# A change to a kernel

A Trainium2 kernel in raw Bass. Each change is traced through the code before it is run; then its result is given, and at the end why.

## The inputs

From the reference program:

~~~python
D_MODEL = 1024
BATCH = 1
SEQ = 512
DEPTH = 1
D_MIX = D_MODEL
D_A = D_MIX // 2
D_B = D_MIX - D_A
HEAD_A = 64
G_A = D_A // HEAD_A
HEAD_B = 64
H_B = D_B // HEAD_B
CHUNK = 128
DECAY_RANK = 64
ICLR_RANK = 64
LN_EPS = 1e-5
GN_EPS = 64e-5
ALPHA = (2 * DEPTH) ** 0.25
BETA = (8 * DEPTH) ** -0.25
N_COLS_A = 3 * D_A
N_COLS_B = 4 * D_B + DECAY_RANK + ICLR_RANK
N_COLS = N_COLS_A + N_COLS_B
DEPTH_2 = 2
N_MIXERS = 2
N_MLA = (DEPTH_2 + 1) // 2
N_HGRN = DEPTH_2 // 2
MLA_HEADS = 8
MLA_Q_LORA = 512
MLA_KV_LORA = 256
MLA_NOPE = 128
MLA_ROPE = 64
MLA_V = 128
ROPE_BASE = 10000.0
ATTN_BLOCK = 128
HGRN_HEADS = 8
HGRN_DK = D_MODEL // HGRN_HEADS
HGRN_DV = D_MODEL // HGRN_HEADS
HGRN_CHUNK = 32
D_FF = 4 * D_MODEL
EPS = 1e-6
_drawn_inputs = setup_inputs
def setup_inputs(seed=0):
    out = dict(first_inputs(seed))
    for name, value in second_inputs(seed + 1).items():
        if name != "x":
            out[name + "_2"] = value
    return out
def setup_inputs(seed=0):
    import zlib
    import numpy as np
    out = dict(_drawn_inputs(seed))
    spreads = {}
    factors = {'ln_v_g': 7.281,
     'ln_v_b': 28.845,
     'gn_g': 4.516,
     'gn_b': 3.895,
     'hgrn_lb_logits_2': 8.0,
     'b_spatial': 3.641}
    for name, (base, spread) in spreads.items():
        noise = np.random.default_rng([zlib.crc32(name.encode()), seed]).standard_normal(out[name].shape)
        drawn = base * np.exp(spread * noise) if base else spread * noise
        out[name] = __import__('jax').numpy.asarray(drawn.astype(out[name].dtype))
    for name, factor in factors.items():
        out[name] = (out[name] * factor).astype(out[name].dtype)
    return out
~~~

## The kernel

This version passes the check below. Parts that the changes do not touch are left out, as marked.

~~~python
from contextlib import ExitStack
import numpy as np
import concourse.bass as bass
from concourse import mybir
F32 = mybir.dt.float32
F32R = mybir.dt.float32r
I32 = mybir.dt.int32
ALU = mybir.AluOpType
ACT = mybir.ActivationFunctionType
AX = mybir.AxisListType.X
P = 128
def block_kernel(nc, x, c, w_ada, b_ada, w_in, mu_b, ln_v_g, ln_v_b, w_spatial, b_spatial, w0, w_up, a0, a_up,
# ... lines 13 to 16 left out
    KT = D // P
# ... lines 18 to 25 left out
    NQ = FF // D
    HEADS = 8
    NOPE, ROPE = 128, 64
    QL = mla_q_norm.shape[1] // P
    KVL = mla_kv_norm.shape[1] // P
    VGRP = 2
# ... lines 32 to 34 left out
    SCALE = float(NOPE + ROPE) ** -0.5
    NEG = -3.0e38
    ctx = ExitStack()
    with ctx:
# ... lines 39 to 46 left out
        WR = at("w_raw", 0, [P, 2, 8, P])
# ... lines 48 to 50 left out
        AH = at("act_high", 40, [P, KT, T], F32R)
        AL = at("act_low", 56, [P, KT, T], F32R)
# ... lines 53 to 55 left out
        TMP = [at(f"tmp{n}", 120 + 2 * n, [P, T]) for n in range(6)]
# ... lines 57 to 103 left out
        S = at("state", 113.25, [P, JA, CH])
# ... lines 105 to 126 left out
        CQ = at("latents", 141, [P, QL + KVL, T])
        CQH = at("latents_high", 153, [P, QL + KVL, T], F32R)
        CQL = at("latents_low", 165, [P, QL + KVL, T], F32R)
# ... lines 130 to 132 left out
        QR = [at(f"q_rope{n}", (179, 141)[n], [P, T]) for n in range(2)]
# ... lines 134 to 184 left out
        PB = [ctx.enter_context(nc.psum_tensor(f"bank{n}", [P, 512], F32)) for n in range(8)]
        rows, col_of = [], {}
        for name, src, n in (("gains", norm_gains.rearrange("l a (k p) -> (l a k) p", p=P), 8 * KT),
# ... lines 188 to 199 left out
                             ("q_norm", mla_q_norm.rearrange("l (k p) -> (l k) p", p=P), QL),
                             ("kv_norm", mla_kv_norm.rearrange("l (k p) -> (l k) p", p=P), KVL),
# ... lines 202 to 217 left out
        H0 = I0 + QL + KVL + 1
        N0 = H0 + VGRP
        V0 = N0 + 5 * HEADS // 2
        F0 = V0 + KT
# ... lines 222 to 225 left out
        USE = {"in": 0, "out": 1, "mla": 2, "mla_o": 3, 0: 4, 1: 6, "hgrn_o": 8, 2: 9}
# ... lines 227 to 248 left out
        w_loaded = [sem("w_loaded0"), sem("w_loaded1")]
        w_hi, w_lo = sem("w_hi"), sem("w_lo")
        job_done = sem("job_done")
# ... lines 252 to 257 left out
        free = {n: sem("free_" + n) for n in ("a", "b", "o", "mi", "h", "mo", "f0", "g", "go", "f1")}
# ... lines 259 to 282 left out
        kr_ready = sem("kr_ready")
        cq_hi, cqh_ready, cq_lo = sem("cq_normed"), sem("cq_high"), sem("cq_low")
        lb_diff, lb_exp = sem("lb_diff"), sem("lb_exp")
        h_q, h_r, h_s, h_mx, h_exp, h_pn, h_pt, h_ptr, h_o, h_or = (
            sem("h_q"), sem("h_r"), sem("h_s"), sem("h_mx"), sem("h_exp"), sem("h_pn"), sem("h_pt"), sem("h_ptr"),
            sem("h_o"), sem("h_or"))
        mx_out, resid_ready = sem("mx_out"), sem("resid_ready")
        m_relu, m_hid, m_hidlo = sem("m_relu"), sem("m_hid"), sem("m_hidlo")
        nm_dev, pre_sq, gained = sem("nm_dev"), sem("pre_sq"), sem("gained")
        f_up, f_dn = [sem("free_up0"), sem("free_up1")], [sem("free_dn0"), sem("free_dn1")]
        g_vt, g_vc = sem("g_vt"), sem("g_vc")
        g_sig, g_gate, g_f, g_ln, g_diff, g_exp, g_ops, g_sc, g_at, g_kt, g_inc, g_st, g_out, g_sq, g_ss, g_sd, g_fin = (
            sem("g_" + n) for n in ("sig", "gate", "f", "ln", "diff", "exp", "ops", "sc", "at", "kt", "inc", "st", "out",
                                    "sq", "ss", "sd", "fin"))
        half_done = sem("half_done")
        hf_sum, hf_stat, hf_dev, hf_diag, hf_rep = (sem("hf_" + n) for n in ("sum", "stat", "dev", "diag", "rep"))
        out_h = sem("out_h")
# ... lines 300 to 308 stand in the diff
        def loads(c):
            return c // 2 + 1 + sum(1 for d in DOUBLE if d <= c and d % 2 == c % 2)
        def mla_pipeline(step):
            step(0, None)
            for n in range(1, HEADS):
                step(n, n - 1)
            step(None, HEADS - 1)
        def add_tile_squares(engine, use, src=M):
            for k in range(1, KT):
                engine.wait_ge(pre_sq, use * KT + k + 1)
                engine.tensor_tensor(SQA[:, :], (src[:, 0, :] if k == 1 else SQA[:, :]), src[:, k, :], ALU.add)
                engine.drain()
# ... lines 321 to 325 left out
        LAT = [QL + k for k in range(KVL)] + list(range(QL))
# ... lines 327 to 343 left out
        uq_v = mla_w_uq[0].rearrange("(k p) n -> p k n", p=P)
# ... lines 345 to 352 left out
        def _(sp):
            sp.dma_start(CSIL[:, 0:KT], c.rearrange("a (p j) -> (a p) j", j=KT)).then_inc(c_loaded, 16)
            for n in range(6):
                if n >= 2:
                    sp.wait_ge(ada_part, n - 1)
                if n == 4:
                    for j in range(2):
                        sp.dma_start(WR[:, j, :, :], w_in_v[:, :, j * P:(j + 1) * P]).then_inc(w_loaded[j], 16)
                sp.dma_start(ADA[:, n % 2], ada_v[:, :, n * T:(n + 1) * T]).then_inc(ada_loaded[n % 2], 16)
            def load(c0, src, r=0, kt=8, m=P):
                if c0 >= 2:
                    sp.wait_ge(w_lo, c0 - 1 + r)
                sp.dma_start(WR[:, c0 % 2, 0:kt, 0:m], src).then_inc(w_loaded[c0 % 2], 16)
            with sp.Fori(1, B0 // 2) as i:
                for s in range(2):
                    load(A0 + 2 + s, w_in_v[:, :, bass.ds(i * 2 * P + s * P, P)], (i - 1) * 2)
            for n, m in enumerate(MIXES):
                load(B0 + n, w_in_v[:, :, (B0 + m) * P:(B0 + m + 1) * P])
            with sp.Fori(0, KT // 2) as i:
                for s in range(2):
                    load(O0 + s, w_out_v[:, :, bass.ds(i * 2 * P + s * P, P)], i * 2)
            for j in range(QL + KVL):
                load(I0 + j, mla_in_v[:, :, LAT[j] * P:(LAT[j] + 1) * P])
            load(H0 - 1, mla_in_v[:, :, (QL + KVL) * P:(QL + KVL) * P + ROPE], m=ROPE)
            for g in range(VGRP):
                sp.wait_ge(w_lo, H0 + g - 1)
                for k in range(KVL):
# ... lines 380 to 393 stand in the diff
                    load(V0 + s, mla_o_v[:, :, bass.ds(i * 2 * P + s * P, P)], i * 2)
            def load_mlp(l, j0):
                with sp.Fori(0, NQ) as q:
                    with sp.Fori(0, KT // 2) as i:
                        for s in range(2):
                            load(j0 + s, w1_v[l][:, :, bass.ds(q * D + i * 2 * P + s * P, P)], q * 2 * KT + i * 2)
                    with sp.Fori(0, KT // 2) as i:
                        for s in range(2):
                            load(j0 + KT + s, w2_v[l][:, bass.ds(q * KT, KT), bass.ds(i * 2 * P + s * P, P)],
                                 q * 2 * KT + i * 2)
            load_mlp(0, F0)
            with sp.Fori(1, HEADS + 1) as h1:
                for j, part in enumerate((1, 0, 2, 3)):
                    load(G0 + j, hg_in_v[:, :, bass.ds(h1 * P + (part * D - P), P)], h1 * 4 - 4)
            with sp.Fori(0, KT // 2) as i:
# ... lines 409 to 412 left out
            for h in range(2):
                for a in range(2):
                    sp.wait_ge((out_h, out_r)[a], HALF_T * (h + 1))
                    sp.dma_start(out_v[:, HALF_T * h:HALF_T * (h + 1), a * T:(a + 1) * T],
                                 OTOK[:, HALF_T * h:HALF_T * (h + 1), a * T:(a + 1) * T]).then_inc(stored, 16)
            sp.wait_ge(stored, 64)
        @block.gpsimd
        def _(gp):
# ... lines 421 to 462 left out
            def low(c0, r=0, kt=8, m=P):
                gp.wait_ge(w_hi, c0 + 1 + r)
                gp.tensor_tensor(WL[:, c0 % 2, 0:kt, 0:m], WR[:, c0 % 2, 0:kt, 0:m],
                                 WH[:, c0 % 2, 0:kt, 0:m].bitcast(F32), ALU.subtract).then_inc(w_lo, 1)
# ... lines 467 to 472 left out
            def low_x(c, c0):
                wh, wl = weights(c, c0)
                gp.wait_ge(w_hi, c + 1)
                gp.tensor_tensor(wl[:, :, :], WR[:, c % 2, :, :], wh[:, :, :].bitcast(F32), ALU.subtract)\
                    .then_inc(w_lo, 1)
# ... lines 478 to 503 left out
            with gp.Fori(0, B0 // 2) as i:
                for s in range(2):
                    low(s, i * 2)
            low(B0)
            low(B0 + 1)
            low(B0 + 2)
# ... lines 510 to 522 left out
            low(B0 + 3)
            gp.drain()
            for half in range(2):
# ... lines 526 to 535 left out
                low(B0 + 4 + half)
                gp.drain()
            gp.tensor_tensor(MSKSD[:, :], MSKS[:, :], MSKD[:, :], ALU.mult).then_inc(const_pool, 1)
            for c in range(B0 + 6, O0):
                low(c)
            with gp.Fori(0, KT // 2) as i:
                for s in range(2):
                    low(O0 + s, i * 2)
            gp.memset(CMASK[:, :], 0.0)
            gp.drain()
            gp.affine_select(out=CMASK[:, :], in_=CMASK[:, :], compare_op=ALU.is_ge, fill=NEG, base=0,
                             pattern=[[-1, P]], channel_multiplier=1).then_inc(const_pool, 1)
            for j in range(QL + KVL):
                low(I0 + j)
                if j == 1:
                    low_of_gained(0, "mla")
# ... lines 552 to 560 stand in the diff
                with gp.Fori(0, KT // 2 - 1) as i:
                    for s in range(2):
                        low(c0 + s, i * 2)
            def low_mlp(c0, i0=2):
                with gp.Fori(i0, NQ * KT - 1) as i:
                    for s in range(2):
                        low(c0 + s, i * 2)
            low_mixer_out(V0)
            boundary(0, V0)
            low(F0 + 4)
            gp.memset(TG[0][:, :], 1.0)
            gp.memset(HRST[:, :], 1.0)
            gp.memset(AT[:, :, :], 0.0)
            low(F0 + 5)
# ... lines 575 to 579 left out
            low(F0 + 6)
# ... lines 581 to 583 left out
            low(F0 + 7)
# ... lines 585 to 590 left out
            with gp.Fori(2, HEADS * 2) as i:
                for s in range(2):
                    low(G0 + s, i * 2)
# ... lines 594 to 599 left out
        def _(pe):
            def job(c0, r, fr, n, kt=8, m=P, hi=AH, lo=AL, k0=0, token_major=False, ready=None, bank=None):
                s = c0 % 2
                bank = bank or PB[s]
                pe.wait_ge(w_lo, c0 + 1 + r)
                pe.wait_ge(fr, n)
                if not token_major:
                    for k in range(kt):
                        if ready is not None:
                            pe.wait_ge(ready[0], ready[1] + k + 1)
                        for w, a in ((WH, hi), (WH, lo), (WL, hi)):
                            mm = pe.matmul(bank[0:m, :], w[:, s, k, 0:m], a[:, k0 + k, :],
                                           start=(k == 0 and w is WH and a is hi), stop=(k == kt - 1 and w is WL))
                else:
                    for t in range(TT):
                        for k in range(kt):
                            for w, a in ((WH, hi), (WH, lo), (WL, hi)):
                                mm = pe.matmul(PB[s][:, t * P:(t + 1) * P], a[:, k0 + k, t * P:(t + 1) * P],
                                               w[:, s, k, :], start=(k == 0 and w is WH and a is hi),
                                               stop=(k == kt - 1 and w is WL))
                mm.then_inc(job_done, 1)
# ... lines 621 to 626 left out
            def modulation(n):
                pe.wait_ge(ada_part, n + 1)
                for b in range(4):
                    for a in range(2):
                        mm = pe.matmul(PB[6][:, 4 * n + b:4 * n + b + 1], TMP[n % 2 * 2 + a][:, b * P:(b + 1) * P],
# ... lines 632 to 649 left out
            def part(c, bank_credit, use, k0, k1, hi=AH, lo=AL):
                if k0 == 0:
                    pe.wait_ge(w_lo, c + 1)
                    pe.wait_ge(*bank_credit)
                for k in range(k0, k1):
                    pe.wait_ge(act_lo, KT * USE[use] + k + 1)
                    for w, a in ((WH, hi), (WH, lo), (WL, hi)):
                        mm = pe.matmul(PB[c % 2][:, :], w[:, c % 2, k, :], a[:, k, :],
                                       start=(k == 0 and w is WH and a is hi), stop=(k == KT - 1 and w is WL))
                if k1 == KT:
                    mm.then_inc(job_done, 1)
            LAG = 5
            def two_jobs(c0, fr, use):
                for k in range(KT + LAG):
                    if k < KT:
                        part(c0, (fr, 1), use, k, k + 1)
                    if k >= LAG:
                        part(c0 + 1, (fr, 2), use, k - LAG, k - LAG + 1)
            two_jobs(A0, free["a"], "in")
            for i in range(2, 2 * JA):
                job(A0 + i, 0, free["a"], i + 1)
                if i in (3, 4):
                    modulation(i + 1)
            with pe.Fori(0, JA // 2) as i:
                for s in range(2):
                    job(A0 + 2 * JA + s, i * 2, free["a"], i * 2 + s + 1 + 2 * JA)
# ... lines 676 to 685 left out
            def mix_jobs(n0, n1):
                for n in range(n0, n1):
                    job(B0 + n, 0, free["b"], n + 1)
# ... lines 689 to 748 left out
            def hs(h, bank):
                return PB[bank][h % 2 * HB:h % 2 * HB + HB, h // 2 * HB:(h // 2 + 1) * HB]
            def each(bank, left, right):
                for h, j, p in heads():
                    mm = pe.matmul(hs(h, bank), left[p:p + HB, j, :], right[p:p + HB, j, :], start=True, stop=True)
# ... lines 754 to 846 left out
            def half_job(c, c0, bank, h, hi, lo, passes, hooks=None, k0=0, k1=KT, first=None, last=None):
                wh, wl = weights(c, c0)
                for k in range(k0, k1):
                    if first is not None:
                        pe.wait_ge(first[0], first[1] + k + 1)
                    for w, a in passes(wh, wl, hi, lo):
                        mm = pe.matmul(bank[:, HALF[h]], w[:, k, :], a[:, k, HALF[h]],
                                       start=(k == 0 and w is wh and a is hi), stop=(k == KT - 1 and a is last))
# ... lines 855 to 857 left out
            def all_passes(wh, wl, hi, lo):
                return (wh, hi), (wl, hi), (wh, lo)
            def hi_passes(wh, wl, hi, lo):
                return (wh, hi), (wl, hi)
            def lo_pass(wh, wl, hi, lo):
                return ((wh, lo),)
# ... lines 864 to 868 left out
            def token_stat(b, h, n_act):
                pe.wait_ge(nm_act, n_act)
                for t in range(h * HALF_T, (h + 1) * HALF_T):
                    mm = pe.matmul(PB[2][:, t:t + 1], TMP[(n_act - 1) % 2][:, t * P:(t + 1) * P], ONES[:, 0:1],
# ... lines 873 to 879 left out
            def tail(b, c0, fr, f0, n_act, hi, lo, ending=False):
                for k in range(WHOLE, KT):
                    pe.wait_ge(w_lo, c0 + k + 1)
                    pe.wait_ge(fr, f0 + k + 1 if k < KT - 1 else f0 + KT - 1)
                    half_job(c0 + k, c0, tail_bank(c0, k, 0), 0, hi, lo, all_passes, last=lo,
                             hooks={6: lambda: token_sum(b, 0)} if k == KT - 1 else None).then_inc(half_done, 1)
                for k in range(WHOLE, KT):
                    if k > WHOLE:
                        pe.wait_ge(fr, f0 + 3 + k - 1)
                    half_job(c0 + k, c0, tail_bank(c0, k, 1), 1, hi, lo, all_passes, last=lo,
# ... lines 890 to 892 left out
            def head(b, c0, fr, f0, n_act):
                c1 = c0 + KT
                def ready(signal, h):
                    return signal, (USE[b] + h) * KT
                for i in range(2):
                    pe.wait_ge(w_lo, c1 + i + 1)
                    pe.wait_ge(fr, f0 + 10 + i)
                    half_job(c1 + i, c0, head_bank(c1, i), 0, AH, AL, hi_passes, first=ready(act_hi, 0),
                             hooks={0: lambda: token_sum(b, 1), 3: lambda: token_stat(b, 1, n_act + 3)} if i else
                             None)
                for i in range(2):
                    half_job(c1 + i, c0, head_bank(c1, i), 0, AH, AL, lo_pass, first=ready(act_lo, 0), last=AL,
                             hooks=None if i else {6: lambda: token_spread(b, 1)})
                pe.wait_ge(w_lo, c1 + 3)
                pe.wait_ge(fr, f0 + 13)
                half_job(c1 + 2, c0, head_bank(c1, 2), 0, AH, AL, all_passes, last=AL)
                for k in range(KT):
                    for i in range(3):
                        half_job(c1 + i, c0, head_bank(c1, i), 1, AH, AL, hi_passes, k0=k, k1=k + 1,
                                 first=ready(act_hi, 1) if i == 0 else None)
                for i in range(3):
                    half_job(c1 + i, c0, head_bank(c1, i), 1, AH, AL, lo_pass, last=AL,
                             first=ready(act_lo, 1) if i == 0 else None).then_inc(job_done, 1)
            def after_head(c0, fr, f0, hook=None):
                c = c0 + KT + 3
                wh, wl = weights(c, c0)
                pe.wait_ge(w_lo, c + 1)
# ... lines 920 to 928 left out
            for k in range(2, PILOT + 1):
                job(O0 + k, 0, free["o"], k + 1)
            pe.wait_ge(ln_dve, 1)
            pe.matmul(PB[2][:, :], ONES[:, :], SQA[:, :], start=True, stop=True).then_inc(ln_pe, 1)
            for k in range(PILOT + 1, KT):
                job(O0 + k, 0, free["o"], k + 1)
# ... lines 935 to 942 left out
            def norm_sum(src=SQA, bank=2):
                norms[0] += 1
                pe.wait_ge(nm_dve, norms[0])
                pe.matmul(PB[bank][:, :], ONES[:, :], src[:, :], start=True, stop=True).then_inc(nm_pe, 1)
# ... lines 947 to 954 left out
            for j in range(2, QL + KVL):
                job(I0 + j, 0, free["mi"], 2 if j < 4 else j - 1, bank=LAT_BANK[j])
                if j == 2:
                    norm_sum(SQK, 3)
            job(H0 - 1, 0, free["mi"], QL + KVL + 1, m=ROPE)
            def value_job(g):
                c = H0 + g
                pe.wait_ge(w_lo, c + 1)
                pe.wait_ge(cq_lo, KVL)
                for t in range(TT):
                    if g:
                        pe.wait_ge(g_vc, (g - 1) * TT + t + 1)
                    for k in range(KVL):
                        for w, a in ((WH, CQH), (WH, CQL), (WL, CQH)):
                            mm = pe.matmul(PB[4 + t][:, :], a[:, QL + k, t * P:(t + 1) * P],
                                           w[:, c % 2, k * 4:k * 4 + 4, :].rearrange("p h d -> p (h d)"),
                                           start=(k == 0 and w is WH and a is CQH), stop=(k == KVL - 1 and w is WL))
# ... lines 972 to 976 left out
            def step(n, o):
                def scores(q):
                    w = (q + 1) * P
                    p = o % 2 * ROPE
                    if q == 3:
                        pe.wait_ge(h_exp, o * TT + 1)
                    ps = PB[SBANK[q]][:, 0:w]
                    pe.matmul(ps, QN[o % 2][:, q * P:w], KN[o % 2][:, 0:w], start=True, stop=False)
                    pe.matmul(ps, QR[o // 2 % 2][p:p + ROPE, q * P:w], KR[p:p + ROPE, 0:w], start=False, stop=True)\
                        .then_inc(h_s, 1)
# ... lines 987 to 992 left out
                def values(q):
                    pe.wait_ge(h_ptr, o * TT + q + 1)
                    for b in range(q + 1):
                        mm = pe.matmul(PB[6][:, q * P:(q + 1) * P], VALL[:, b, o * P:(o + 1) * P], PT[:, q % 2, b, :],
                                       start=(b == 0), stop=(b == q))
                    if q == TT - 1:
                        mm.then_inc(h_o, 1)
                def nope(k0, k1):
                    c = nope_job(n)
                    if k0 == 0:
                        pe.wait_ge(w_lo, c + 1)
                        pe.wait_ge(h_q, 2 * n + 1)
# ... lines 1005 to 1012 stand in the diff
                    if k1 == QL:
                        mm.then_inc(job_done, 1)
                if o is not None:
                    pe.wait_ge(h_q, o * 2 + 3)
                    pe.wait_ge(h_r, o // 2 + 1)
                    scores(0)
                    scores(1)
                    scores(2)
# ... lines 1021 to 1056 stand in the diff
                    part(V0 + 1, (free["mo"], 2), "mla_o", 2, 4)
# ... lines 1058 to 1065 stand in the diff
            def squares_at(n):
                return QL + KVL + 11 * n + WHOLE + SPLIT
            whole_jobs(V0, free["mo"], 0, AH, AL)
            tail(0, V0, free["mo"], 0, squares_at(0), AH, AL)
            head(0, V0, free["mo"], 0, squares_at(0))
            def mlp(l, j0, c_before, fr_before, f0_before):
                def up(q, i0):
                    with pe.Fori(i0, KT // 2) as i:
                        for s in range(2):
                            job(j0 + s, q * 2 * KT + i * 2, f_up[l], q * KT + i * 2 + s + 1)
                def down(q, last=False):
                    hold((f_up[l], q * KT + KT + 1))
                    for s in range(2):
                        job(j0 + KT + s, q * 2 * KT, f_dn[l], q * KT + s + 1, hi=HH, lo=HL,
                            ready=(m_hidlo, q * KT + l * NQ * KT) if s == 0 else None)
                    if last:
                        return whole_jobs(j0 + KT + q * 2 * KT, f_dn[l], q * KT, HH, HL)
                    with pe.Fori(1, KT // 2) as i:
                        for s in range(2):
                            job(j0 + KT + s, q * 2 * KT + i * 2, f_dn[l], q * KT + i * 2 + s + 1, hi=HH, lo=HL)
                def column(q):
                    for s in range(2):
                        hold((f_dn[l], q * KT + s + 1))
                        job(j0 + s, q * 2 * KT, f_up[l], q * KT + s + 1)
# ... lines 1090 to 1105 left out
            mlp(0, F0, V0, free["mo"], 0)
# ... lines 1107 to 1109 left out
            def hgrn(n, o, second=False):
                if second:
                    pe.wait_ge(w_lo, G0 + 5)
# ... lines 1113 to 1117 left out
                    job(G0 + 5, 0, free["g"], 6)
# ... lines 1119 to 1129 left out
                elif n is not None:
                    if not second:
                        job(G0, n * 4, free["g"], n * 4 + 1)
                else:
                    pe.wait_ge(free["g"], HEADS * 4 + 2)
                    part(W0, (free["go"], 1), "hgrn_o", 0, 3, HH, HL)
# ... lines 1136 to 1146 left out
                if n is not None and o is not None and not second:
                    job(G0 + 1, n * 4, free["g"], n * 4 + 2)
                if n is None:
                    part(W0, (free["go"], 1), "hgrn_o", 3, 7, HH, HL)
# ... lines 1151 to 1161 left out
                if n is not None:
                    if o is not None:
                        job(G0 + 2, n * 4, free["g"], n * 4 + 3)
                else:
                    part(W0 + 1, (free["go"], 2), "hgrn_o", 0, 2, HH, HL)
# ... lines 1167 to 1169 left out
                if n is None:
                    part(W0 + 1, (free["go"], 2), "hgrn_o", 2, 4, HH, HL)
                if n is not None:
                    if o is not None:
                        job(G0 + 3, n * 4, free["g"], n * 4 + 4)
# ... lines 1175 to 1186 left out
            part(W0, (free["go"], 1), "hgrn_o", KT - 1, KT, HH, HL)
            part(W0 + 1, (free["go"], 2), "hgrn_o", 4, KT, HH, HL)
# ... lines 1189 to 1212 left out
        def _(act):
# ... lines 1214 to 1217 left out
            def high(c0, r=0, kt=8, m=P):
                act.wait_ge(w_loaded[c0 % 2], loads(c0) * 16 + r * 8)
                if c0 >= 2:
                    act.wait_ge(job_done, c0 - 1 + r)
                act.activation(WH[:, c0 % 2, 0:kt, 0:m], WR[:, c0 % 2, 0:kt, 0:m], ACT.Copy).then_inc(w_hi, 1)
# ... lines 1223 to 1225 left out
            high(0)
            high(1)
# ... lines 1228 to 1233 left out
            for i in range(3 * JA):
                if i:
                    high(A0 + i + 1)
# ... lines 1237 to 1239 left out
                elif i < 2 * JA:
# ... lines 1241 to 1259 left out
            def shifted(n):
                high(B0 + n + 1)
# ... lines 1262 to 1266 left out
            for n in range(4 * JA + 1):
# ... lines 1268 to 1271 left out
                elif n == 2:
# ... lines 1273 to 1275 left out
                elif n == 7:
# ... lines 1277 to 1280 left out
                elif n == 8:
# ... lines 1282 to 1287 left out
                elif n == 4 * JA - 2:
# ... lines 1289 to 1291 left out
            def values(k):
                for half in range(2):
                    act.activation(VS[:, :, half * CH:(half + 1) * CH],
                                   RKVG[:, 2 * JA:3 * JA, bass.ds(k * CH, CH)], ACT.Copy)
                act.drain()
                act.sem_inc(ch_vs, 1)
            def step(k1, s1, k2, s2, k3, s3):
                if k1 is not None:
# ... lines 1300 to 1311 left out
                    values(following(k1))
# ... lines 1313 to 1335 left out
            values(0)
# ... lines 1337 to 1342 left out
            high(O0 + 1)
# ... lines 1344 to 1351 left out
            for h in range(2):
                act.dma_start(FC[h * ROPE:(h + 1) * ROPE, :], inv_freq).then_inc(pos_loaded, 16)
# ... lines 1354 to 1359 left out
            for k in range(2, 6):
                high(O0 + k)
            for k in range(3):
                square_centred(k)
            high(O0 + 6)
            square_centred(3)
            high(O0 + 7)
# ... lines 1367 to 1371 left out
            high(I0)
            square_centred(6)
            high(I0 + 1)
# ... lines 1375 to 1380 left out
            def squares_of(src, n, ready, first):
                for k in range(n):
                    squares[0] += 1
                    if ready is not None:
                        act.wait_ge(ready, first + k)
                    act.wait_ge(nm_sq, squares[0])
                    act.activation(TMP[(squares[0] - 1) % 2][:, :], src[:, k, :], ACT.Square).then_inc(nm_act, 1)
            def rstd_of(n, dst, bank, eps=3):
                norms[0] += 1
                act.wait_ge(nm_pe, norms[0])
                act.activation(dst[:, :], PB[bank][:, :], ACT.Ln, scale=1.0 / n, bias=CST[:, eps:eps + 1])
# ... lines 1392 to 1405 left out
            high(I0 + 2)
            rstd_of(D, R1, 2)
            def latent_high(k):
                g = col("q_norm", k) if k < QL else col("kv_norm", k - QL)
                act.activation(CQH[:, k, :], CQ[:, k, :], ACT.Copy, scale=g).then_inc(cqh_ready, 1)
# ... lines 1411 to 1413 left out
            high(I0 + 3)
            square_latent(1)
            high(I0 + 4)
            square_latent(2)
            rstd_of(KVL * P, R3, 3)
            high(I0 + 5)
            square_latent(3)
            for k in range(KVL):
                act.wait_ge(cq_hi, k + 1)
                latent_high(QL + k)
            latent_high(0)
            latent_high(1)
            high(I0 + 6)
# ... lines 1427 to 1430 left out
            high(H0)
            square_latent(5)
            latent_high(3)
            high(H0 + 1)
# ... lines 1435 to 1442 left out
            high(N0, kt=QL)
            norms[0] += 1
            act.wait_ge(nm_pe, norms[0])
            act.activation(RQ, PB[2][:, 0:TT], ACT.Sqrt, scale=1.0 / (QL * P), bias=CST[:, 3:4]).then_inc(nm_dev, 1)
            act.sem_inc(h_q, 1)
            values_copied(1)
            def step(n, o):
                def exponentials(q):
                    w = (q + 1) * P
                    act.wait_ge(h_mx, o * TT + q + 1)
                    act.activation(PRB[q][:, 0:w], PB[SBANK[q]][:, 0:w], ACT.Exp, scale=RQS[:, q:q + 1],
                                   bias=SMALL[:, 8 + q:9 + q], accum_out=SMALL[:, 16 + q:17 + q])
                    act.drain()
                    act.sem_inc(h_exp, 1)
                def turned(q):
                    act.wait_ge(h_pt, o * TT + q + 1)
                    act.activation(PT[:, q % 2, 0:q + 1, :].rearrange("p b s -> p (b s)"),
                                   PB[4 + q % 2][:, 0:(q + 1) * P], ACT.Copy).then_inc(h_ptr, 1)
# ... lines 1461 to 1466 stand in the diff
                    high(key_job(n), kt=KVL)
                if o is not None:
# ... lines 1469 to 1500 stand in the diff
                    act.activation(AH[:, o:o + 1, :], PB[6][:, :].rearrange("p (a t) -> p a t", a=1), ACT.Copy)\
                        .then_inc(act_hi, 1)
            mla_pipeline(step)
            def high_x(c, c0, done=None):
                act.wait_ge(w_loaded[c % 2], loads(c) * 16)
                if done is not None:
                    act.wait_ge(job_done, done)
                act.activation(weights(c, c0)[0][:, :, :], WR[:, c % 2, :, :], ACT.Copy).then_inc(w_hi, 1)
            outs = [0]
            def square_out(k, cols, bank=None):
                squares[0] += 1
                outs[0] += 1
                act.wait_ge(mx_out, outs[0])
                act.wait_ge(nm_sq, squares[0] + (0 if bank is None else 1))
                dst = TMP[(squares[0] - 1) % 2] if bank is None else bank
                act.activation(dst[:, cols], M[:, k, cols], ACT.Square).then_inc(nm_act, 1)
            def boundary(b, c0, gains, scaled=False, prefetched=True):
# ... lines 1518 to 1539 left out
                for k in range(WHOLE):
                    if k == 0 and not prefetched:
                        high(c0 + 1)
                    if 0 < k < WHOLE - 1:
                        high(c0 + 1 + k)
                    if k == WHOLE - 2:
                        high(c0 + WHOLE)
# ... lines 1547 to 1574 left out
            boundary(0, V0, (0, 2))
            def mlp(l, j0):
                act.sem_inc(f_up[l], 2)
                def up(q, first=False):
                    if first:
                        high(j0 + 4)
                        for n in range(3):
                            hidden(0, n // 2, n % 2, head_bank(j0, n))
                        high(j0 + 5)
                        hidden(0, 1, 1)
                        hidden(0, 2, 0)
                        high(j0 + 6)
                        hidden(0, 2, 1)
                    with act.Fori(KT // 2 - 1 if first else 0, KT // 2) as i:
                        for s in range(2):
                            high(j0 + 1 + s, q * 2 * KT + i * 2)
                            hidden(q, i, s)
                def hidden(q, i, s, bank=None):
                    act.wait_ge(job_done, j0 + 1 + s + q * 2 * KT + i * 2)
                    act.wait_ge(m_hid, l * NQ * KT + q * KT + i * 2 + s + 1)
                    act.activation(TMP[2 + s][:, :], (bank if bank is not None else PB[(j0 + s) % 2])[:, :], ACT.Relu)
# ... lines 1596 to 1598 left out
                    act.activation(HH[:, bass.ds(i * 2 + s, 1), :],
                                   TMP[2 + s][:, :].rearrange("p (a t) -> p a t", a=1), ACT.Square)\
                        .then_inc(m_relu, 1)
                def down(q):
                    with act.Fori(0, KT // 2) as i:
                        for s in range(2):
                            high(j0 + KT + 1 + s, q * 2 * KT + i * 2)
# ... lines 1606 to 1617 left out
            high(G0 + 4)
            rstd_of(D, R1, 2)
            def hgrn(n, o, second=False):
                if o is None:
                    high(G0 + 5)
# ... lines 1623 to 1626 left out
                if n is not None:
                    act.wait_ge(free["g"], n * 4 + 3)
                    act.activation(FG[:, :], TG[2][:, :], ACT.Sigmoid).then_inc(g_sig, 1)
                    if o is not None:
                        high(G0 + 2, n * 4)
                    act.wait_ge(g_f, n + 1)
                    act.activation(TG[2][:, :], FG[:, :], ACT.Ln).then_inc(g_ln, 1)
                    if o is not None:
                        high(G0 + 3, n * 4)
# ... lines 1636 to 1654 left out
                if n is not None and o is not None:
                    high(G0 + 4, n * 4)
# ... lines 1657 to 1663 left out
                if n is not None:
# ... lines 1665 to 1667 left out
                    if o is not None:
                        high(G0 + 5, n * 4)
# ... lines 1670 to 1687 left out
        def _(dve):
# ... lines 1689 to 1701 left out
            def weigh(n):
# ... lines 1703 to 1705 left out
                for j in range(KT):
                    acc, w, cj = TMP[n % 2 * 2 + j % 2], ADA[:, n % 2, j, :], CSIL[:, KT + j:KT + j + 1]
# ... lines 1708 to 1727 left out
            for k in range(KT):
                t = TMP[4 + k % 2]
# ... lines 1730 to 1740 left out
            def mix(n):
                s, m = n % 2, MIXES[n]
                dve.wait_ge(p_copied, n + 1)
                tt(TMP[4 + s][:, :], PR[:, s, 0:T], PR[:, s, 1:T + 1], SUB)
                dve.drain()
                stt(WAD[:, :] if m == LOWR else RKVG[:, m, :], TMP[4 + s][:, :], col("mu", m), PR[:, s, 1:T + 1],
# ... lines 1747 to 1786 left out
            for j in range(JA):
                dve.wait_ge(sp_done, j + 1)
                t = TMP[4 + j % 2]
# ... lines 1790 to 1812 left out
            for j in range(JA):
                t = TMP[4 + j % 2]
# ... lines 1815 to 1847 left out
            def copied(dst, bank, signal):
                dve.tensor_copy(dst[:, :, :].rearrange(flat), PB[bank][:, 0:JA * CH]).then_inc(signal, 1)
            def added(dst, bank, plus, signal):
                tt(dst[:, :, :].rearrange(flat), PB[bank][:, 0:JA * CH], plus[:, :, :].rearrange(flat), ADD)\
# ... lines 1852 to 2000 left out
            for part in (hi1, hi2, float(2 * np.pi - hi1 - hi2)):
                stt(ANG[:, :], SIN[:, :], -part, ANG[:, :], MUL, ADD)
# ... lines 2003 to 2047 left out
            def boundary(b, c0, fr, layer, which, adding=False):
                whole = slice(0, T)
                inner = HALF_T * P
                def evict(k, cols, bank):
                    outs[0] += 1
                    if adding:
                        tt(M[:, k, cols], bank[:, cols], M[:, k, cols], ADD)
                    else:
                        dve.tensor_copy(M[:, k, cols], bank[:, cols])
# ... lines 2057 to 2059 left out
                def add_square(cols, first=False, bank=None):
                    squares[0] += 1
                    dve.wait_ge(nm_act, squares[0])
                    t = TMP[(squares[0] - 1) % 2] if bank is None else bank
# ... lines 2064 to 2097 left out
                for k in range(WHOLE, KT):
# ... lines 2099 to 2102 left out
                    if k < KT - 1:
                        add_square(HALF[0], bank=PB[5])
# ... lines 2105 to 2111 left out
                add_square(HALF[1], bank=PB[5])
                dve.wait_ge(job_done, c0 + KT - 1)
                evict(KT - 2, HALF[1], tail_bank(c0, KT - 2, 1))
                add_square(HALF[1], bank=PB[5])
# ... lines 2116 to 2120 left out
            def rope(dst, src, a, b):
                hf, rows = ROPE // 2, src.shape[0]
                for r in range(0, rows, ROPE):
                    tt(b[r:r + hf, :], src[r + hf:r + ROPE, :], SIN[r + hf:r + ROPE, :], MUL)
                    tt(b[r + hf:r + ROPE, :], src[r:r + hf, :], SIN[r:r + hf, :], MUL)
                tt(a[0:rows, :], src, COS[0:rows, :], MUL)
                dve.drain()
                return tt(dst, a[0:rows, :], b[0:rows, :], ADD)
# ... lines 2129 to 2131 left out
            def latent_square(j):
                squares[0] += 1
                dve.wait_ge(nm_act, squares[0])
                t, total = TMP[(squares[0] - 1) % 2], (SQK if j < KVL else SQA)
                if j in (0, KVL):
# ... lines 2137 to 2140 left out
                if j in (KVL - 1, QL + KVL - 1):
# ... lines 2142 to 2147 left out
            def latent_low(j):
                k = LAT[j]
                dve.wait_ge(cqh_ready, j + 1)
                stt(CQL[:, k, :], CQ[:, k, :], col("q_norm", k) if k < QL else col("kv_norm", k - QL),
                    CQH[:, k, :].bitcast(F32), MUL, SUB).then_inc(cq_lo, 1)
# ... lines 2153 to 2171 left out
            for k in range(QL, QL + KVL):
# ... lines 2173 to 2185 left out
            for r in (ROPE // 2, ROPE + ROPE // 2):
                dve.tensor_scalar(SIN[r:r + ROPE // 2, :], SIN[r:r + ROPE // 2, :], -1.0, None, MUL)
# ... lines 2188 to 2191 left out
            tt(TMP[2][0:ROPE, :], PB[(H0 - 1) % 2][0:ROPE, :], R1[0:ROPE, :], MUL)
            dve.drain()
            rope(KR[0:ROPE, :], TMP[2][0:ROPE, :], TMP[4], TMP[5])
            tt(KR[ROPE:P, :], TMP[4][0:ROPE, :], TMP[5][0:ROPE, :], ADD)
            after(kr_ready)
# ... lines 2197 to 2204 left out
            def step(n, o):
# ... lines 2206 to 2218 left out
                    dve.drain()
                    dve.tensor_scalar(PRB[q][:, 0:w], PRB[q][:, 0:w], SMALL[:, 24 + q:25 + q], None, MUL)\
                        .then_inc(h_pn, 1)
                if o is not None:
                    row_max(0)
                    row_max(1)
                    normalise(0)
                    row_max(2)
                    normalise(1)
                    row_max(3)
                    normalise(2)
                    normalise(3)
# ... lines 2231 to 2237 stand in the diff
                    tt(AL[:, o:o + 1, :], PB[6][:, :].rearrange("p (a t) -> p a t", a=1),
                       AH[:, o:o + 1, :].bitcast(F32), SUB)
                    dve.drain()
                    dve.sem_inc(act_lo, 1)
                    dve.sem_inc(h_or, 1)
            dve.sem_inc(free["mo"], 2)
            mla_pipeline(step)
            n = HEADS
            l0, l1 = col("lb", 0, n), col("lb", n, n)
            tt(LBS[:, 0:n], l0, l1, ALU.max)
            dve.drain()
            tt(LBS[:, n:2 * n], l0, LBS[:, 0:n], SUB)
            tt(LBS[:, 2 * n:3 * n], l1, LBS[:, 0:n], SUB)
            after(lb_diff)
            boundary(0, V0, free["mo"], 0, 1)
# ... lines 2253 to 2267 left out
            def mlp(l, j0):
# ... lines 2269 to 2271 left out
                def up(q):
                    with dve.Fori(0, KT // 2) as i:
                        for s in range(2):
                            n = l * NQ * KT + q * KT + i * 2 + s
                            dve.wait_ge(m_relu, n * 2 + 1)
                            tt(TMP[4 + s][:, :], TMP[2 + s][:, :], TMP[2 + s][:, :], MUL)
                            after(m_hid)
                            dve.wait_ge(m_relu, n * 2 + 2)
                            tt(HL[:, bass.ds(i * 2 + s, 1), :], TMP[4 + s][:, :].rearrange("p (a t) -> p a t", a=1),
# ... lines 2281 to 2315 left out
            def hgrn(n, o, second=False):
                def scaled(j, dst):
                    dve.wait_ge(job_done, n * 4 + G0 + j + 1)
                    bank = head_bank(G0, j) if o is None else PB[4] if second and j == 0 else PB[(G0 + j) % 2]
                    tt(dst[:, :], bank[:, :], R1[:, :], MUL).then_inc(free["g"], 1)
# ... lines 2321 to 2412 left out
~~~

## The check

Each version is built for the chip and then run in the instruction-level simulator with its race detector on. The run must end, and the outputs must be finite and agree with the reference within bounds. A version can fail by a data race, a semaphore race, a deadlock, NaN or inf, wrong values, a read of memory that it has not written, or a refusal by the build. The simulator fills memory that was never written with NaN and refuses most reads of bytes that still belong to an earlier tile.

## Change 1, to the kernel above

~~~diff
--- before.py
+++ after.py
@@ -300,9 +300,11 @@
         out_t, out_r, stored = sem("out_t"), sem("out_r"), sem("stored")
         block = ctx.enter_context(nc.Block())
         def nope_job(n):
-            return N0 + 5 * (n // 2) + 3 * (n % 2)
+            return N0 + 5 * (n // 2) + 3 * (n % 2) + (n == 0)
         def rope_job(n):
-            return N0 + 5 * (n // 2) + 1
+            return N0 + 5 * (n // 2) + (n > 0)
+        def rope_bank(n):
+            return PB[rope_job(n) % 2] if n else PB[7]
         def key_job(n):
             return N0 + 5 * (n // 2) + 2 + 2 * (n % 2)
         DOUBLE = [H0 + g for g in range(VGRP)] + [rope_job(n) for n in range(0, HEADS, 2)]
@@ -380,14 +382,17 @@
                     sp.dma_start(WR[:, (H0 + g) % 2, k * 4:k * 4 + 4, :],
                                  ukv_v[:, k, :].rearrange("p (h a d) -> p h a d", a=2, d=P)[:, g * 4:g * 4 + 4, 1, :])\
                         .then_inc(w_loaded[(H0 + g) % 2], 16)
+            def load_rope(n):
+                sp.wait_ge(w_lo, rope_job(n) - 1)
+                for h in range(2):
+                    at0 = (n + h) * (NOPE + ROPE) + NOPE
+                    sp.dma_start(WR[:, rope_job(n) % 2, 0:QL, h * ROPE:(h + 1) * ROPE],
+                                 uq_v[:, :, at0:at0 + ROPE]).then_inc(w_loaded[rope_job(n) % 2], 16)
+            load_rope(0)
             for n in range(HEADS):
                 load(nope_job(n), uq_v[:, :, n * (NOPE + ROPE):n * (NOPE + ROPE) + NOPE], kt=QL)
-                if n % 2 == 0:
-                    sp.wait_ge(w_lo, rope_job(n) - 1)
-                    for h in range(2):
-                        at0 = (n + h) * (NOPE + ROPE) + NOPE
-                        sp.dma_start(WR[:, rope_job(n) % 2, 0:QL, h * ROPE:(h + 1) * ROPE],
-                                     uq_v[:, :, at0:at0 + ROPE]).then_inc(w_loaded[rope_job(n) % 2], 16)
+                if n and n % 2 == 0:
+                    load_rope(n)
                 load(key_job(n), ukv_v[:, :, n * 2 * P:n * 2 * P + P], kt=KVL)
             with sp.Fori(0, KT // 2) as i:
                 for s in range(2):
@@ -552,9 +557,10 @@
             low(H0 - 1, m=ROPE)
             for g in range(VGRP):
                 low(H0 + g)
+            low(rope_job(0), kt=QL)
             for n in range(HEADS):
                 low(nope_job(n), kt=QL)
-                if n % 2 == 0:
+                if n and n % 2 == 0:
                     low(rope_job(n), kt=QL)
                 low(key_job(n), kt=KVL)
             def low_mixer_out(c0):
@@ -1005,8 +1011,6 @@
                         if n % 2:
                             pe.wait_ge(h_r, n // 2 + 1)
                     for k in range(k0, k1):
-                        if n == 0:
-                            pe.wait_ge(cq_lo, KVL + k + 1)
                         for w, a in ((WH, CQH), (WH, CQL), (WL, CQH)):
                             mm = pe.matmul(PB[c % 2][:, :], w[:, c % 2, k, :], a[:, k, :],
                                            start=(k == 0 and w is WH and a is CQH), stop=(k == QL - 1 and w is WL))
@@ -1021,36 +1025,39 @@
                 if n is None:
                     pe.wait_ge(h_q, HEADS * 2 + 1)
                     part(V0, (free["mo"], 1), "mla_o", 0, 3)
+                if n == 0:
+                    job(rope_job(n), 0, h_q, 1, kt=QL, hi=CQH, lo=CQL, ready=(cq_lo, KVL), bank=rope_bank(n))
+                    pe.wait_ge(kr_ready, 1)
                 if n is not None:
                     nope(0, QL // 2)
-                if o is not None:
-                    scores(3)
-                if n is not None:
-                    nope(QL // 2, QL)
                 if o == 0:
                     pe.wait_ge(g_vc, VGRP * TT)
                 if o is not None:
                     turn(0)
+                    scores(3)
                     turn(1)
                     pe.wait_ge(h_or, o + 1)
                     values(0)
-                if o is None:
-                    pe.wait_ge(kr_ready, 1)
-                if n is not None and n % 2 == 0:
+                if n is not None:
+                    nope(QL // 2, QL)
+                if n is None:
+                    part(V0, (free["mo"], 1), "mla_o", 3, 5)
+                if o is not None:
+                    values(1)
+                if n and n % 2 == 0:
                     job(rope_job(n), 0, h_q, 2 * n + 1, kt=QL, hi=CQH, lo=CQL)
                 if n is None:
-                    part(V0, (free["mo"], 1), "mla_o", 3, 7)
+                    part(V0, (free["mo"], 1), "mla_o", 5, 7)
                 if o is not None:
                     turn(2)
-                    values(1)
                 if n is None:
                     part(V0 + 1, (free["mo"], 2), "mla_o", 0, 2)
-                if n is not None and n % 2 == 0 and o is not None:
+                if o is not None and (n is None or n % 2 == 0):
                     turn(3)
                 if n is not None:
                     job(key_job(n), 0, h_q, 2 * n + 2, kt=KVL, hi=CQH, lo=CQL, k0=QL)
                 if o is not None:
-                    if n is None or n % 2:
+                    if n is not None and n % 2:
                         turn(3)
                     values(2)
                 if n is None:
@@ -1058,8 +1065,9 @@
                 if o is not None:
                     values(3)
             mla_pipeline(step)
+            part(V0 + 1, (free["mo"], 2), "mla_o", 4, KT - 1)
             part(V0, (free["mo"], 1), "mla_o", KT - 1, KT)
-            part(V0 + 1, (free["mo"], 2), "mla_o", 4, KT)
+            part(V0 + 1, (free["mo"], 2), "mla_o", KT - 1, KT)
             def whole_jobs(c0, fr, f0, hi, lo):
                 for k in range(2, WHOLE):
                     job(c0 + k, 0, fr, f0 + k + 1, hi=hi, lo=lo)
@@ -1461,6 +1469,9 @@
                 even = n is not None and n % 2 == 0
                 if n is None:
                     high(V0 + 1)
+                elif n == 0:
+                    high(nope_job(n), kt=QL)
+                    high(key_job(n), kt=KVL)
                 elif even:
                     high(rope_job(n), kt=QL)
                 else:
@@ -1469,32 +1480,28 @@
                     exponentials(0)
                     exponentials(1)
                     exponentials(2)
+                    turned(0)
+                    turned(1)
                     exponentials(3)
                 if n is not None:
                     c = nope_job(n)
                     act.wait_ge(job_done, c + 1)
                     act.activation(QN[n % 2][:, :], PB[c % 2][:, :], ACT.Copy).then_inc(h_q, 1)
-                if even:
+                if even and n:
                     high(key_job(n), kt=KVL)
                 if o is not None:
-                    turned(0)
-                    turned(1)
-                if n is not None and not even:
+                    turned(2)
+                if o is not None and (n is None or even):
+                    turned(3)
+                if n is not None:
                     if n + 1 < HEADS:
                         high(nope_job(n + 1), kt=QL)
                     else:
                         high(V0)
-                if o is not None:
-                    turned(2)
-                if even:
-                    high(nope_job(n + 1), kt=QL)
-                if even and o is not None:
-                    turned(3)
-                if n is not None:
                     c = key_job(n)
                     act.wait_ge(job_done, c + 1)
                     act.activation(KN[n % 2][:, :], PB[c % 2][:, :], ACT.Copy).then_inc(h_q, 1)
-                if o is not None and not even:
+                if o is not None and n is not None and not even:
                     turned(3)
                 if o is not None:
                     act.wait_ge(h_o, o + 1)
@@ -2231,7 +2238,7 @@
                 if n is not None and n % 2 == 0:
                     c = rope_job(n)
                     dve.wait_ge(job_done, c + 1)
-                    rope(QR[n // 2 % 2][:, :], PB[c % 2][:, :], TMP[4], TMP[5])
+                    rope(QR[n // 2 % 2][:, :], rope_bank(n)[:, :], TMP[4], TMP[5])
                     after(h_r)
                 if o is not None:
                     dve.wait_ge(act_hi, o + 8 * USE["mla_o"] + 1)
~~~

### Trace

1. Hunks, in order.
 - The job numbers change: rope(0) becomes N0, nope(0) becomes N0+1, and key(0) stays N0+2. `rope_bank(0)` is PB[7]. DOUBLE follows `rope_job`.
 - SP issues `load_rope(0)` before nope(0). Pool runs `low(rope_job(0))` first.
 - PE `nope` drops its `cq_lo` wait for n == 0.
 - PE `step` gains a rope(0) job into PB[7], then `kr_ready`. `scores(3)` moves after `turn(0)`. The second half of nope, values(1), turn(3) and the `part` ranges also move.
 - The tail splits the V0+1 part into 4..6 and 7.
 - ACT raises nope(0) and key(0) in step 0. turned(0) and turned(1) go before exponentials(3), and turned(2), turned(3) and the highs are reordered.
 - DVE reads `rope_bank(n)` for the rotation.

2. Weight numbering. QL=4, KVL=2, N0=H0+2.
 - The order on SP and Pool is N0 (rope), N0+1 (nope), N0+2 (key), N0+3 (nope 1), N0+4 (key 1), N0+5 (nope 2), N0+6 (rope 2), N0+7 (key 2).
 - On ACT, `high(N0, kt=QL)` before the steps now raises rope(0), with the same kt.
 - Step 0 then raises N0+1, waiting for job_done >= N0, and N0+2, waiting for job_done >= N0+1, which is rope(0) done.
 - `loads(N0)` counts N0 itself in DOUBLE, matching the two DMAs of `load_rope(0)`. Slots N0%2 and (N0+1)%2 alternate as before. The numbering holds.

3. Does nope(0) lack low latents? The rope(0) job has `ready=(cq_lo, KVL)` and waits for cq_lo >= 3, 4, 5, 6 on the same queue before nope(0). That covers all four q latents.

4. Ordinary banks in step 0.
 - nope(0) writes PB[(N0+1)%2] = PB[(H0-1)%2], the bank DVE reads in `tt(TMP[2][0:ROPE, :], PB[(H0 - 1) % 2][0:ROPE, :], ...)`. `pe.wait_ge(kr_ready, 1)` now stands before nope(0) and closes that.
 - key(0) writes PB[N0%2] after h_q >= 2, which follows nope(0).

5. The new bank, PB[7]. Who used it last?
 - `value_job(g)` writes `PB[4 + t][:, :]` for t = 0..3, so PB[7] at t=3 for both groups.
 - Group 1 waits `g_vc >= (g-1)*TT+t+1`, at most 4, which says only that group 0 was copied out. Group 1's own copies bring g_vc to 5..8.
 - The printed PE wait for those is `if o == 0: pe.wait_ge(g_vc, VGRP * TT)`, in step(1, 0), after rope(0).

6. Could another wait of rope(0) imply that copy? Its waits are w_lo >= N0+1, h_q >= 1 and cq_lo >= 3..6. On ACT the order is `high(N0, kt=QL)`, then the Sqrt into RQ, then `act.sem_inc(h_q, 1)`, then `values_copied(1)`.
 - w_lo N0+1 comes from Pool after w_hi N0+1, from `high(N0)`, ahead of `values_copied(1)`.
 - h_q = 1 is raised on the line before `values_copied(1)`.
 - cq_lo comes from `latent_low`, which waits on `cqh_ready`. Its last increment is `latent_high(3)`, before `high(H0 + 1)`.
 - None of the three follows the group 1 copies. `kr_ready` is waited on after the rope job and is a DVE signal anyway.

7. What do the left-out lines allow? The body of `values_copied` and the end of `value_job` are not printed. The exact thresholds of g_vc require in-order increments, and the call `values_copied(1)` is on ACT with group index 1, so the read of PB[4+t], t=3 included, sits there. A hidden PE wait for g_vc = 8 before `step` would make the printed one at o == 0 pointless.
 - So the rope(0) matmul with start=True into PB[7] is unordered with ACT's read of group 1, t=3.
 - The Trainium skill's PSUM page says a TensorE write and a ScalarE access on one bank and quadrant at once is a collision, not arbitrated. Here even the data can be replaced before being read.
 - Before the change rope(0) went to PB[(N0+1)%2], outside banks 4..7.

8. PB[7] afterwards: DVE reads it in `rope(...)` after job_done >= N0+1 and raises h_r. PE's step(1,0) waits h_r >= 1 before any scores, so if SBANK contains bank 7 it is ordered.

9. The odd step (1,0), for deadlock.
 - PE runs scores 0..2, nope half, turn(0), scores(3), turn(1), values(0), nope rest, values(1), turn(2), key, turn(3), values(2), values(3).
 - ACT runs exp 0..2, turned 0 and 1, exp 3, the QN copy, turned(2), high(nope 2), the KN copy, turned(3).
 - DVE runs row_max 0, 1, normalise 0, row_max 2, normalise 1, row_max 3. turn(0) needs normalise(0), and turn(1) needs normalise(1), neither of which needs scores(3). exp 3 needs row_max 3, which needs scores(3) after turn(0). There is no cycle.
 - turned(2) rewrites PT slot 0 after turn(2), which follows values(0). turned(3) rewrites slot 1 after turn(3), which follows values(1).

10. The even step (2,1).
 - ACT raises N0+6 at the start, needing job N0+4 done. It raises N0+7 after nope(2) (N0+5). After turned(2) and turned(3) it raises N0+8, needing rope(2) (N0+6) done.
 - PE issues rope(2), turn(2), turn(3), then key(2), so this order agrees.
 - rope(2) writes PB[N0%2] after h_q >= 5, which is the KN copy of key(1).

11. The last step (None, 7): `part` V0 covers 0-3, 3-5, 5-7, then 7-8. V0+1 covers 0-2, 2-4, 4-7, 7-8. Every k is covered once, and stop falls at k=7. act_lo for heads 0..6 is available before head 7 finishes.

12. Weighing. Steps 2-4 and 8-11 hold. Step 5 leaves PE's rope(0) write of PB[7] without an order against ACT's copy of the second value group, a missing edge on every schedule. Wrong V rows could follow, but a race detector should meet the unordered access first. The remaining doubt is the unprinted value-copy code. The forecast is a data race on PSUM bank 7.

Verdict before the run: it fails with a data race (chance of passing: 14 in 100).

### Result

The version failed with a data race.

~~~text
PsumBankConflict: PSUM bank conflict (core 0): Activation READ(bank7) and the earlier PE WRITE(bank7) both use PSUM bank 7, partitions 0-31, and nothing orders them: the earlier instruction is PE instruction #2759 and engine Activation is only synchronized with PE instructions through #2757.
Prior Instruction I-3922 :  PE Matmult out=[dt.float32@bank7_set:[[512, 128], [1, 512]]] in=[dt.float32r@latents_low_146_set:[[3072, 128], [1, 512]], dt.float32r@w_high_50_set:[[2048, 128], [1, 128]]] start_tensor_calc=False stop_tensor_calc=False tile_size=(128, 128) tile_position=(0, 0) 
Current Instruction I-8952 : ACT Activation wait:S[job_done]>=46 out=[dt.float32@v_mla_156_set+3584:[[4096, 128], [1, 512]]] in=[dt.float32@bank7_set:[[512, 128], [1, 512]], 0, 1, 0] func=ActivationFunctionType.Copy  update:S[g_vc]++1
~~~

## Trying a fix

Step 5 found this fault: Activation's `job_done>=46` read of bank7 is the group 1, t=3 copy raising `g_vc`, and PE #2759 is a rope(0) matmul on `latents_low`, beyond #2757. The repair must put the full `VGRP * TT` wait before that job.

~~~diff
--- before.py
+++ after.py
@@ -1027,4 +1027,5 @@
                     part(V0, (free["mo"], 1), "mla_o", 0, 3)
                 if n == 0:
+                    pe.wait_ge(g_vc, VGRP * TT)
                     job(rope_job(n), 0, h_q, 1, kt=QL, hi=CQH, lo=CQL, ready=(cq_lo, KVL), bank=rope_bank(n))
                     pe.wait_ge(kr_ready, 1)
~~~

With `g_vc` at 8, every value copy has left banks 4 to 7 before rope(0) starts in PB[7]. ACT calls `values_copied(1)` before its step 0 waits on `job_done`, and both value jobs precede rope(0) on PE, so the wait should close no cycle. The later wait at `o == 0` is then redundant but harmless. The remaining risk is a second fault in the reordered turns or in left-out lines such as `SBANK`, hidden by this early stop. Chance of passing: 85 in 100.

The patched version passed the check.

The pass confirms that the wait cures the fault and closes no cycle in the simulator; the patched version was not run on a chip. The eighth `g_vc` increment is the last copy, so a smaller count would not do. The patch gives up the overlap of rope(0) with the group 1 copies and leaves the wait at `o == 0` redundant. "The repair must put" is too strong: a free bank outside 4 to 7 would also avoid this conflict.

## Why change 1 failed

The deciding rule is on the Trainium skill's PSUM page: different engines' accesses to one bank and quadrant must be ordered. Before the change rope(0) used a bank outside 4 to 7. A chip could be harmed (not run): the page gives a collision error with wrong reads, and the matmul can replace the values before ACT reads them.

The trace in hindsight. The forecast of the trace was right, and steps 5 to 7 decided it. Step 7 rested on left-out lines: the body of `values_copied` and the end of `value_job`. It inferred that ACT reads bank 7 there and that no unseen PE wait comes first, and the message settles both. The pass of the patched version supports the absence of a deadlock found in steps 9 and 10. No second fault showed.

To carry over. When a job moves earlier or is given another PSUM bank, find the earlier reads and writes of that bank by other engines, and check that a wait ahead of the job's first write on its own queue, directly or through other engines, follows them. A wait that stands only in a later step, as the one on `g_vc` did here, does not order this write.
